# A change to a kernel

A Trainium2 kernel in Tile for eight cores. Each change is traced through the code before it is run; then its result is given, and at the end why.

## The inputs

From the reference program:

~~~python
D_MODEL = 1024
BATCH = 1
SEQ = 512
DEPTH = 2
GRID_W = 64
CTX_LEN = 256
N_MIXERS = 2
N_ATTN_LAYERS = (DEPTH + 1) // 2
N_SSM_LAYERS = DEPTH // 2
HEAD_DIM = 128
N_HEADS = D_MODEL // HEAD_DIM
N_KV_HEADS = 2
KV_REP = N_HEADS // N_KV_HEADS
Q_BLOCK = 128
ROPE_THETA = 10000.0
SSM_GROUP = 16
SSM_GROUPS = D_MODEL // SSM_GROUP
SSM_STATE = 64
STEP_MIN = 1e-3
STEP_MAX = 1e-1
D_FF = 2816
CONV_W = 3
N_MOD = 6
EPS = 1e-6
kernel_name = "hybrid_attn_s5_convffn_dit"
~~~

The reference program's inputs, by name, type and shape, before any split over the cores:

~~~text
x: bfloat16 [1, 512, 1024]
c: bfloat16 [1, 1024]
ctx: bfloat16 [1, 256, 1024]
c_ctx: bfloat16 [1024]
w_mod: bfloat16 [2, 1024, 6144]
b_mod: bfloat16 [2, 6144]
g_pre_mix: bfloat16 [2, 1024]
g_post_mix: bfloat16 [2, 1024]
g_pre_ffn: bfloat16 [2, 1024]
g_post_ffn: bfloat16 [2, 1024]
w_qkv: bfloat16 [1, 1024, 1536]
q_norm_g: bfloat16 [1, 128]
k_norm_g: bfloat16 [1, 128]
w_o: bfloat16 [1, 1024, 1024]
ssm_lambda_re: bfloat16 [1, 2, 64, 64]
ssm_lambda_im: bfloat16 [1, 2, 64, 64]
ssm_log_step: bfloat16 [1, 2, 64]
ssm_b_re: bfloat16 [1, 2, 64, 64, 16]
ssm_b_im: bfloat16 [1, 2, 64, 64, 16]
ssm_c_re: bfloat16 [1, 2, 64, 16, 64]
ssm_c_im: bfloat16 [1, 2, 64, 16, 64]
ssm_d: bfloat16 [1, 1024]
w_glu_a: bfloat16 [1, 1024, 1024]
w_glu_b: bfloat16 [1, 1024, 1024]
w_up: bfloat16 [2, 1024, 5632]
conv_w: bfloat16 [2, 3, 5632]
conv_b: bfloat16 [2, 5632]
w_down: bfloat16 [2, 2816, 1024]
~~~

## The kernel

This version passes the check below. Parts that the changes do not touch are left out, as marked.

~~~python
import math
import numpy as np
import concourse.bass as bass
from concourse import mybir
F32 = mybir.dt.float32
F16 = mybir.dt.float16
BF = mybir.dt.bfloat16
I32 = mybir.dt.int32
ACT = mybir.ActivationFunctionType
ALU = mybir.AluOpType
AX = mybir.AxisListType
GROUPS = [list(range(8))]
CORES = ("core_a", "core_b", "hbm")
EPS = 1e-6
KT = 8
NCTX, NLAT = 32, 64
FW = (128, 128, 96)
CTX, LAT = 0, 1
NS = (NCTX, NLAT)
def input_shard_spec():
    return {
        "c": (None, CORES),
        "c_ctx": (CORES,),
        "w_mod": (None, CORES, None),
# ... lines 25 to 56 left out
class K:
    def __init__(self, tc, ins, out):
        self.tc, self.nc, self.ins, self.out = tc, tc.nc, ins, out
# ... lines 60 to 62 left out
        self.pl, self.uid_mm = None, 0
        self.L = None
        self.parts = ((0, 3), (3, 6), (6, 8))
    def sync(self, inst, other):
        self.tc.add_manual_dep(
            inst.ins, other.ins.name,
            mybir.DependencyInfo(mybir.DependencyClass.Sync, mybir.DependencyReason.DATA), reason="gate")
    def table(self, name):
        self.nc.scalar.preload_act_table_set(name)
    def act(self, out, in_, func, **kw):
        return self.nc.scalar.activation(out, in_, func, **kw)
    def t(self, shape, dt, name, tag=None, pool=None, **kw):
        self.uid += 1
        pool = pool or self.sb
        return pool.tile(shape, dt, name=f"{name}_{self.uid}", tag=tag or f"{name}_{self.uid}", **kw)
# ... lines 78 to 83 left out
    def ps(self):
        self.uid += 1
        if self.pl is not None and self.uid_mm % 7 >= 3:
            p = self.pl.tile([128, 512], F32, name=f"mx_{self.uid}", tag="mx", bufs=4)
        else:
            p = self.pp.tile([128, 512], F32, name=f"mm_{self.uid}", tag="mm", bufs=3)
        self.uid_mm += 1
        return p
# ... lines 92 to 94 left out
    def psx(self):
        self.uid += 1
        return self.pp.tile([128, 512], F32, name=f"pre_{self.uid}", tag="pre", bufs=1)
    def psk(self):
        return self.ps()
    def coll(self, out, in_, kind, pat):
        with self.tc.collective(replica_groups=GROUPS, shared_outs=[out], sems=1) as cc:
            (r,) = cc.sems
            i = cc.remote_dma_broadcast_einops(out, in_, remote_sem=r, **{kind: pat})
            cc.wait_inc(r, i, acquire=[out])
    def block(self, outs):
        return self.tc.collective(replica_groups=GROUPS, shared_outs=outs, sems=len(outs))
    def send(self, cc, i, out, in_, kind):
        pat = {"repeat": "R p f -> S p R f", "rearrange": "R p S f -> S p R f"}[kind]
        n = cc.remote_dma_broadcast_einops(out, in_, remote_sem=cc.sems[i], **{kind: pat})
        cc.wait_inc(cc.sems[i], n, acquire=[out])
    def warm(self, n):
        p = self.psx()
        for _ in range(n):
            self.nc.tensor.matmul(p[:], lhsT=self.ones[:], rhs=self.wtile[:], start=True, stop=True)
    def allgather(self, out, in_):
        self.coll(out, in_, "repeat", "R p f -> S p R f")
    def alltoall(self, out, in_):
        self.coll(out, in_, "rearrange", "R p S f -> S p R f")
# ... lines 119 to 122 left out
    def run(self):
        tc, nc = self.tc, self.nc
        E = mybir.EngineType
        with tc.sbuf_pool(name="sb", bufs=1) as self.sb, tc.sbuf_pool(name="rot", bufs=2) as self.rot_pool, \
                tc.psum_pool(name="pp", bufs=1) as self.pp, \
                tc.manual_schedule(engines={E.PE, E.DVE, E.Activation, E.SP, E.Pool}):
          with tc.sbuf_pool(name="early", bufs=1) as self.E, tc.psum_pool(name="pe", bufs=1) as self.pe:
            self.setup()
            self.entry()
            self.qkv()
            V, P = nc.vector, nc.gpsimd
# ... lines 134 to 143 stand in the diff
            self.weights_sum(1)
            next(self.bc)
            self.wo(LAT, 1)
            bl = self.boundary(LAT, self.pwo[LAT], self.PM[0, 0], self.G[0, 1], self.S[0, 1], 0, cc, 2)
# ... lines 148 to 155 stand in the diff
            self.load_down(0, gate)
            self.conv_cols()
            upc = self.ffn_up(0, CTX)
            next(upc)
            next(bl)
            self.drain(bl)
            block.__exit__(None, None, None)
            self.mod_copy()
            self.mod_gather()
            self.weights_sum(2)
            self.pool_products(2)
            self.table("silu_and_others")
          with tc.sbuf_pool(name="late", bufs=1, reuse_waits="tile") as self.L, \
                  tc.psum_pool(name="pl", bufs=1, reuse_waits="tile") as self.pl:
            self.U = self.t([64, 8, 2, 16, 8], F16, "U", pool=self.L)
            P.memset(self.U[:].rearrange("p a b c d -> p (a b c d)"), 0.0)
            self.drain(upc)
            up = self.ffn_up(0, LAT)
            next(up)
            self.drain(self.ffn_down(0, CTX))
            self.mod_finish()
# ... lines 177 to 203 stand in the diff
            self.kernel(5, 0)
            next(el)
            self.table("gelu_apprx_tanh_and_others")
            self.kernel(6, 0)
            self.drain(el)
            self.kernel(7, 0)
            self.toeplitz()
            for b in range(2, 4):
                for r in range(2):
                    self.turn_weights(b, r)
            self.ssm()
            self.table("abs_reciprocal_sqrt_and_small")
            self.glu_end()
            self.table("silu_and_others")
            self.warm(10)
            self.drain(self.ffn_up(1, LAT))
            self.table("abs_reciprocal_sqrt_and_small")
            self.drain(self.ffn_down(1, LAT))
            self.warm(5)
            self.drain(self.ffn_end(1, LAT))
    def drain(self, g):
        for _ in g:
            pass
    def load(self, out, in_, gate=None, eng=None):
        d = (eng or self.nc.sync).dma_start(out=out, in_=in_)
        if gate is not None:
            self.sync(d, gate)
# ... lines 231 to 236 stand in the diff
        self.H = H = (slice(0, 64), slice(64, 128))
        aq, gq = nc.scalar, nc.gpsimd
        self.ones = t([128, 128], BF, "ones")
        nc.vector.memset(self.ones[:], 1.0)
        self.wtile = t([128, 512], BF, "wtile")
        nc.vector.memset(self.wtile[:], 0.0)
        self.eps = t([128, 3], F32, "eps")
        for i, v in enumerate((EPS, 4 * EPS, math.pi / 2)):
            nc.vector.memset(self.eps[:, i:i + 1], v)
        self.vr3 = t([16, 352], BF, "vr3", pool=self.E)
# ... lines 247 to 255 stand in the diff
        for d in range(2):
            for i, nm in enumerate(("ssm_lambda_im", "ssm_lambda_re")):
                self.load(self.lam[H[d], 1 - i, :], ins[nm][0][d].rearrange("g n -> n g"), eng=gq)
        for d in range(2):
            self.load(self.lst[H[d], :], ins["ssm_log_step"][0][d:d + 1, :].to_broadcast([64, 8]), eng=aq)
        self.c16 = t([128, 352], F16, "c16")
        self.load(self.c16[:], k16[:, 0:352])
        xo = t([96, 1024], BF, "xo", pool=self.E)
        self.xo = [xo[64:96, :], xo[0:64, :]]
        for s, nm in ((LAT, "x"), (CTX, "ctx")):
            self.load(self.xo[s], ins[nm][0][bass.ds(pid * NS[s], NS[s]), :])
        self.load(self.c32[:], k32[:])
        vr1 = t([112, 128], BF, "vr1", pool=self.E)
        self.load(vr1[0:96, :], ins["b_mod"].rearrange("l (m p) -> (l m) p", p=128))
        self.load(vr1[96:112, :], ins["g_pre_mix"].rearrange("l (k p) -> (l k) p", p=128))
        vr2 = t([51, 128], BF, "vr2", pool=self.E)
        self.ident, self.rotm, self.perm = (self.c16[:, a:b] for a, b in ((0, 128), (128, 256), (256, 352)))
        self.rope = t([128, 1024], F16, "rope", pool=self.E)
        self.cos, self.sin = self.rope[:, 0:512], self.rope[:, 512:1024]
# ... lines 275 to 285 left out
    def columns_late(self):
        nc = self.nc
        p = self.psx()
# ... lines 289 to 293 left out
        self.gd = self.gT[:, 66:67]
    def g(self, kind, l):
        o = 16 * kind + 8 * l
        return self.gT[:, o:o + 8]
    def load_qk(self, gate):
        ins, t, pid = self.ins, self.t, self.pid
        self.wqkv = t([128, KT, 3, 128], BF, "wqkv", pool=self.E)
        wq = ins["w_qkv"][0].rearrange("(k p) n -> p k n", p=128)
        kv = (pid // 4) * 128
        for i, o in ((1, kv + 1024), (0, pid * 128)):
            self.load(self.wqkv[:, :, i, :], wq[:, :, bass.ds(o, 128)], gate)
# ... lines 305 to 311 stand in the diff
        for j, nm in enumerate(("q_norm_g", "k_norm_g", "ssm_d")):
            self.load(vr2[48 + j:49 + j, :], ins[nm][:, :], gate)
        for h in range(2):
# ... lines 315 to 320 stand in the diff
                self.load(self.raw[self.H[d], i], self.ins[("ssm_b_re", "ssm_b_im")[i]][0][d].rearrange("g n c -> n g c"), eng=self.nc.gpsimd)
    def bulk(self, gate):
        nc, ins, t, pid, H = self.nc, self.ins, self.t, self.pid, self.H
        self.load(self.rope[:], self.k16[:, 352:], gate)
        self.load(self.wmb[:], ins["w_mod"][0][:, 2048:6144], gate)
        self.wo_w = t([128, 8, 1024], BF, "wo", tag="w16")
        src = ins["w_o"][0].rearrange("(k p) n -> p k n", p=128)
        for h in range(2):
            self.load(self.wo_w[:, 4 * h:4 * h + 4], src[:, 4 * h:4 * h + 4], gate)
        self.wu, self.wd = [], []
        self.load_up(0, gate)
        self.load_mod(gate, 0)
    def load_mod(self, gate, part):
        ins, t = self.ins, self.t
        if part == 0:
            self.wm1 = []
        for tag, a, b in ((("wma", 0, 2048), ("ut1", 5120, 6144)), (("wd", 2048, 5120),))[part]:
            tile = t([128, b - a], BF, "wmt", tag=tag)
            self.load(tile[:], ins["w_mod"][1][:, a:b], gate)
            self.wm1.append((tile, a, b))
    def load_ffn(self, l, gate):
        self.load_up(l, gate)
        self.load_down(l, gate)
    def load_up(self, l, gate):
        ins, t, pid = self.ins, self.t, self.pid
        wu = t([128, KT, 2, 352], BF, "wu", tag="wu")
        src = ins["w_up"][l].rearrange("(k p) n -> p k n", p=128)
        for h in (1, 0):
            self.load(wu[:, :, h, :], src[:, :, bass.ds(pid * 352 + 2816 * h, 352)], gate)
        self.wu.append(wu)
    def load_down(self, l, gate):
        ins, t = self.ins, self.t
        wd = t([128, 3, 1024], BF, "wd", tag="wd")
        self.load(wd[:, 0:2, :], ins["w_down"][l][0:256, :].rearrange("(k p) n -> p k n", p=128), gate)
        self.load(wd[0:96, 2, :], ins["w_down"][l][256:352, :], gate)
        self.wd.append(wd)
    def conv_cols(self):
        nc = self.nc
        self.cv = self.t([128, 48], F32, "cv")
        p = self.ps()
        for ft in range(3):
            w = FW[ft]
            nc.tensor.matmul(p[0:w, 16 * ft:16 * ft + 16], lhsT=self.vr3[:, 128 * ft:128 * ft + w], rhs=self.ident[0:16, 0:16], start=True, stop=True)
        nc.vector.tensor_copy(self.cv[:, 0:32], p[:, 0:32])
        nc.vector.tensor_copy(self.cv[0:96, 32:48], p[0:96, 32:48])
    def entry(self):
        nc, t, H = self.nc, self.t, self.H
        V = nc.vector
        self.raw = t([128, 2, 8, 16], BF, "raw")
        self.crow = t([128, 2, 2, 64], BF, "crow")
# ... lines 371 to 377 stand in the diff
        dt = t([128, 8], F32, "dt", pool=self.E)
        W = t([128, 3, 8], F32, "ssw", pool=self.E)
        self.warm(8)
        self.mod_gemv(0, 0, 2, [(self.wma, 0, 2048)])
        g = self.mod_send()
        self.load_qk(g)
        self.act(dt[:], self.lst[:], ACT.Exp)
        V.tensor_mul(W[:, 0], self.lam[:, 0], dt[:])
        V.scalar_tensor_tensor(W[:, 1], self.lam[:, 1], 1.0 / (2 * math.pi), dt[:], ALU.mult, ALU.mult)
        self.reduce_turns(W[:, 1], W[:, 1], 8)
        self.reduce_turns(W[:, 2], W[:, 1], 8, 16.0)
        rbs, xr, px = [], [], []
        for s in range(2):
            n = NS[s]
            p = self.ps()
            o = (64, 0)[s]
            for k in range(KT):
                nc.tensor.matmul(p[:, k * n:(k + 1) * n], lhsT=self.xo[s][:, 128 * k:128 * k + 128], rhs=self.ident[o:o + n, o:o + n], start=True, stop=True)
            px.append(p)
        sqs = [self.rt([128, KT * n], BF, "bsq%d" % n) for n in NS]
        for s in range(2):
            self.act(sqs[s][:], px[s][:, 0:KT * NS[s]], ACT.Square)
        for s in range(2):
            rbs.append(self.stat(sqs[s], NS[s]))
# ... lines 402 to 405 left out
        mag = self.mag = t([128, 8, 34], F32, "mag")
        ang = self.ang = t([128, 2, 8, 82], F32, "ang")
        f0, f1 = (ang[:, i].rearrange("p b c -> p (b c)") for i in range(2))
        nc.gpsimd.tensor_tensor(mag[:], b(0, 34), c(0, 34), ALU.mult)
        self.load_raw()
        V.tensor_tensor(ang[:, 0, :, 0:34], b(1, 34), c(0, 34), ALU.mult)
        V.tensor_tensor(ang[:, 0, :, 34:82], b(2, 48), c(34, 48), ALU.mult)
        self.S_rot, self.C_rot = ang[:, 0, :, 34:82], ang[:, 1, :, 34:82]
        k = self.t([128, 656], F32, "pk", pool=self.E)[:]
        for s in range(2):
            n = NS[s]
# ... lines 417 to 425 stand in the diff
        self.table("silu_and_others")
        for s in range(2):
            self.act(self.x[s][:], px[s][:, 0:KT * NS[s]], ACT.Identity)
        self.mod_finish()
        G, S = self.G[0, 0], self.S[0, 0]
        self.ev = [self.ev_tiles(s) for s in range(2)]
        with self.block([a[:] for e in self.ev for a in e]) as cc:
            for s in range(2):
                n = NS[s]
                v3 = lambda a: a.rearrange("p (k n) -> p k n", n=n)
                bk = lambda a: a[:, s, :].unsqueeze(2).to_broadcast([128, KT, n])
                h = t([128, KT, n], F16, "h", tag="h%d" % s, bufs=2)
# ... lines 438 to 452 stand in the diff
        pv = p[:, 0:(m1 - m0) * 16].rearrange("p (c s) -> p c s", s=2)
        for c in range((m1 - m0) * 8):
            o = (m0 * 8 + c) * 128
            w, a = next((w, a) for w, a, b in wm if a <= o < b)
            nc.tensor.matmul(pv[:, c, :], lhsT=w[:, o - a:o - a + 128], rhs=self.silu[:], start=True, stop=True)
        self.pend = (l, m0, m1, pv)
    def mod_copy(self):
        l, m0, m1, pv = self.pend
        mine = self.t([128, 2, (m1 - m0) * 8], F32, "modp")
        cp = self.nc.vector.tensor_copy(mine[:], pv.rearrange("p c s -> p s c"))
        self.pend = (l, m0, m1, mine)
# ... lines 464 to 494 left out
    def pre_vec(self, l, i):
        nc = self.nc
        g = self.G[l, i] = self.t([128, 2, 8], F32, "G")
        for s in range(2):
            nc.vector.scalar_tensor_tensor(g[:, s], self.modT[:, l, s, 3 * i + 1, :], 1.0, self.g(2 * i, l), ALU.add, ALU.mult)
        self.S[l, i] = self.modT[:, l, :, 3 * i, :]
# ... lines 501 to 508 left out
    def qkv(self):
        nc, t = self.nc, self.t
        self.qT, self.kT = [None, None], [None, None]
        self.v = t([128, 6, 128], BF, "v", pool=self.E)
        def proj(s, which, p, ks=range(KT)):
            n = NS[s]
            for k in ks:
                i = nc.tensor.matmul(p[:, 0:8 * n].rearrange("p (r n) -> p r n", n=n), lhsT=self.wqkv[:, k, which, :], rhs=self.evk(s, k), start=(k == 0), stop=(k == KT - 1))
            return i
        vt = t([128, 768], BF, "vt", pool=self.E)
        def values(s):
            p = self.ps()
            proj(s, 2, p)
            o, w = (0, 256) if s == CTX else (256, 512)
            self.act(vt[:, o:o + w], p[:, 0:w], ACT.Identity)
        def turn_values(a, b, e):
            p = self.ps()
# ... lines 526 to 528 left out
        def square(p):
            sq = self.rt([128, 512], BF, "sq", self.E)
            self.act(sq[:], p, ACT.Square)
            return sq
        def stat(sq):
            p2 = self.ps()
            nc.tensor.matmul(p2[:], lhsT=self.ones[:], rhs=sq[:], start=True, stop=True)
            rb = self.e2([128, 512], F32)
            self.rsqrt(rb[:], p2[:], 1.0 / 128)
            return rb
        def norm(p, which, rb, N):
            qn = t([128, N], F16, "qn", pool=self.E)
            nc.vector.scalar_tensor_tensor(qn[:], p, self.gq[:, which:which + 1], rb, ALU.mult, ALU.mult)
            return qn
        def rope(qn):
            p3 = self.ps()
            nc.tensor.matmul(p3[:], lhsT=self.rotm, rhs=qn[:], start=True, stop=True)
            a = self.rt([128, 512], F16, "ra", self.E)
            b = self.rt([128, 512], F16, "rbb", self.E)
            nc.vector.tensor_mul(a[:], qn[:], self.cos)
            nc.vector.tensor_mul(b[:], p3[:], self.sin)
            q = t([128, 512], F16, "qr", pool=self.E)
            nc.vector.tensor_add(q[:], a[:], b[:])
            return q
        def diag(m):
            nc.vector.reciprocal(m[:, 2:3], m[:, 1:2])
            dg = self.rt([128, 128], F16, "dgp", self.E)
            nc.vector.tensor_scalar(dg[:], self.ident, m[:, 2:3], None, ALU.mult)
            return dg
        def soften(pr, m, p):
            self.act(pr, p, ACT.Exp, bias=m[:, 0:1], accum_out=m[:, 1:2])
        send = [t([128, 8, n], BF, "os", pool=self.E) for n in NS]
        self.orecv = [t([128, 8, n], BF, "or") for n in NS]
        every = self.mod_slots(0, 2, 6)
# ... lines 563 to 568 stand in the diff
        next(bx)
        pc = self.ps()
        self.bulk(proj(CTX, 1, pc[:, 0:256]))
        proj(CTX, 0, pc[:, 256:512])
        sc = square(pc[:, 0:512])
        pl = [self.ps2(), self.ps2()]
        proj(LAT, 1, pl[0][:, 0:512], range(0, 4))
        self.columns_late()
        rc = stat(sc)
        proj(LAT, 1, pl[0][:, 0:512], range(4, 8))
        sk = square(pl[0][:, 0:512])
        proj(LAT, 0, pl[1][:, 0:512], range(0, 4))
        rk = stat(sk)
        proj(LAT, 0, pl[1][:, 0:512], range(4, 8))
        self.kT[CTX] = norm(pc[:, 0:256], 1, rc[:, 0:256], 256)
        self.qT[CTX] = norm(pc[:, 256:512], 0, rc[:, 256:512], 256)
# ... lines 585 to 593 stand in the diff
        psc = self.psx()
        mc = [self.rt([128, 3], F32, "mxc", self.E) for _ in range(2)]
        cs = [slice(256 * i, 256 * i + 256) for i in range(2)]
        prc = t([128, 512], F16, "prc", pool=self.E)
        for i in range(2):
            nc.tensor.matmul(psc[:, cs[i]], lhsT=self.qT[CTX][:, 128 * i:128 * i + 128], rhs=self.kT[CTX][:], start=True, stop=True)
        qn = norm(pl[1][:, 0:512], 0, rq[:], 512)
        pv = self.ps()
        proj(LAT, 2, pv, range(0, 2))
        self.qT[LAT] = rope(qn)
        proj(LAT, 2, pv, range(2, 6))
# ... lines 605 to 610 left out
        def scores(i):
            q = self.qT[LAT][:, 128 * i:128 * i + 128]
            p = sp[i] = self.ps2()
            nc.tensor.matmul(p[:, 256:512], lhsT=q, rhs=self.kT[CTX][:], start=True, stop=True)
            nc.tensor.matmul(p[:, 512:1024], lhsT=q, rhs=self.kT[LAT][:], start=True, stop=True)
# ... lines 616 to 618 left out
        def turn(i, dg):
            pts[i] = [self.ps(), self.ps()]
            for j in range(6):
                nc.tensor.matmul(pts[i][j // 3][:, 128 * (j % 3):128 * (j % 3) + 128], lhsT=prs[i][:, 128 * j:128 * j + 128], rhs=dg[:], start=True, stop=True)
        def turn_ctx():
            p = self.ps()
# ... lines 625 to 627 left out
        def mix_ctx(pt):
            pTc = t([128, 4, 128], F16, "pTc", pool=self.E)
            self.act(pTc[:].rearrange("p a b -> p (a b)"), pt[:], ACT.Identity)
            p = self.psx()
# ... lines 632 to 635 left out
        def leave_ctx(p):
            self.act(send[CTX][:].rearrange("p a b -> p (a b)"), p[:, 0:256], ACT.Identity)
            self.send(cc, 1, self.orecv[CTX][:], send[CTX][:], "rearrange")
        def copy_out(i, j):
            if i not in pTs:
                pTs[i] = self.rt([128, 6, 128], F16, "pT", self.E)
            self.evac(j, pTs[i][:, 3 * j:3 * j + 3, :].rearrange("p a b -> p (a b)"), pts[i][j][:, 0:384])
        def mix(i):
            p = po[i] = self.psx()
            for kt in range(6):
                nc.tensor.matmul(p[:, 0:128], lhsT=self.v[:, kt, :], rhs=pTs[i][:, kt, :], start=(kt == 0), stop=(kt == 5))
        def leave(i):
            return self.act(send[LAT][:, 2 * i:2 * i + 2, :].rearrange("p a b -> p (a b)"), po[i][:, 0:128], ACT.Identity)
        pTs, po = {}, {}
        def tile(i):
            pr = prs[i] = self.rt([128, 768], F16, "pr", self.E)
# ... lines 652 to 656 left out
        proj(LAT, 2, pv, range(6, 8))
        tile(0)
        self.act(vt[:, 256:768], pv[:], ACT.Identity)
        self.mod_gemv(0, 2, 6, [(self.wmb, 2048, 6144)])
# ... lines 661 to 664 left out
        self.send(cc, 0, every[:], self.mine(), "repeat")
# ... lines 666 to 670 left out
        for i in range(1, 6):
# ... lines 672 to 696 left out
            if i == 3:
                self.drain(bx)
                self.pwo = [[], []]
                self.wo(CTX, 0)
        self.send(cc, 2, self.orecv[LAT][:], send[LAT][:], "rearrange")
        block.__exit__(None, None, None)
        self.wo(CTX, 1)
        self.table("abs_reciprocal_sqrt_and_small")
        self.mod_finish()
    def wo(self, s, half):
        nc = self.nc
        n = NS[s]
        p = self.ps()
        for i in range(4):
            m = 4 * half + i
            for k in range(KT):
                nc.tensor.matmul(p[:, i * n:(i + 1) * n], lhsT=self.wo_w[:, k, 128 * m:128 * m + 128], rhs=self.orecv[s][:, k, :], start=(k == 0), stop=(k == KT - 1))
        self.pwo[s].append((p[:, 0:4 * n], 4 * half, 4 * half + 4))
    def stat(self, sq, n, eps=0):
        nc = self.nc
        p = self.ps()
        for k in range(KT):
            nc.tensor.matmul(p[:, 0:n], lhsT=self.ones[:], rhs=sq[:, k * n:(k + 1) * n], start=(k == 0), stop=(k == KT - 1))
        rb = self.rt([128, n], BF, "rstd%d" % n)
        self.rsqrt(rb[:], p[:, 0:n], 1.0 / 1024, eps)
        return rb
    def post(self, s, zs, PM, eps):
        nc = self.nc
        n = NS[s]
        v3 = lambda a: a.rearrange("p (k n) -> p k n", n=n)
# ... lines 727 to 742 stand in the diff
        yield 1
    def boundary(self, s, zs, PM, G, S, eps, cc=None, first=0):
        nc, t = self.nc, self.t
        n = NS[s]
        v3 = lambda a: a.rearrange("p (k n) -> p k n", n=n)
        parts = [slice(0, 4), slice(4, 8)] if s == LAT else [slice(0, 8)]
        bk = lambda a, ks: a[:, s, ks].unsqueeze(2).to_broadcast([128, ks.stop - ks.start, n])
        bt = lambda a, ks: a.unsqueeze(1).to_broadcast([128, ks.stop - ks.start, n])
        yield from self.post(s, zs, PM, eps)
        zm, rb = self.zm, self.rb
        xn = t([128, KT * n], F32, "xn", tag="x%d" % s, bufs=2)
        sq2 = self.rt([128, KT * n], BF, "bsq%d" % n)
        for ks in parts:
            c = slice(ks.start * n, ks.stop * n)
            nc.vector.tensor_tensor(v3(zm[:, c]), v3(zm[:, c]), bt(rb[:], ks), ALU.mult)
# ... lines 758 to 760 left out
        yield 1
        xg = self.rt([128, KT * n], BF, "zm%d" % n)
        nc.vector.tensor_tensor(v3(xg[:]), v3(xn[:]), bk(G, slice(0, 8)), ALU.mult)
        rb2 = self.stat(sq2, n)
        yield 1
        self.h = h = t([128, KT, n], F16, "h", tag="h%d" % s, bufs=2)
        for i, ks in enumerate([slice(0, 4), slice(4, 8)] if cc else [slice(0, 8)]):
            x3 = v3(xg[:])[:, ks]
            nc.vector.tensor_tensor(x3, x3, bt(rb2[:], ks), ALU.mult)
            self.hgate = nc.vector.tensor_tensor(h[:, ks], x3, bk(S, ks), ALU.add)
            if cc:
                self.send_h(cc, first + i, s, i, h)
    def ev_tiles(self, s):
        return [self.t([128, 8, 4 * NS[s]], F16, "ev", tag="ev%d%d" % (s, i)) for i in range(2)]
    def evk(self, s, k):
        return self.ev[s][k // 4][:].rearrange("p r (k n) -> p r k n", n=NS[s])[:, :, k % 4, :]
    def send_h(self, cc, i, s, half, h):
        self.send(cc, i, self.ev[s][half][:], h[:, 4 * half:4 * half + 4, :].rearrange("p k n -> p (k n)"), "repeat")
    def ffn_up(self, l, s):
        nc, t = self.nc, self.t
        n = NS[s]
# ... lines 782 to 784 left out
        def gate(ft, ys):
            w = FW[ft]
            eng = nc.gpsimd if s == LAT and ft < 2 else nc.vector
# ... lines 788 to 790 left out
        for ft in range(3):
# ... lines 792 to 795 left out
            def mm(h, ks):
                if h not in pp:
                    pp[h] = self.ps()
                for k in ks:
                    i = nc.tensor.matmul(pp[h][0:w, 0:N].rearrange("p (r n) -> p r n", n=n), lhsT=self.wu[l][:, k, h, 128 * ft:128 * ft + w], rhs=self.evk(s, k), start=(k == 0), stop=(k == KT - 1))
                    if l == 0 and s == LAT and (ft, h) in ((0, 0), (2, 1)) and k == 0:
                        self.late_loads(i, ft)
            if ft == 0:
                mm(1, range(4))
                mm(0, range(4))
                if l == 0 and s == CTX:
                    yield "first"
            for h in (1, 0):
                mm(h, range(4 if ft == 0 else 0, KT))
# ... lines 810 to 813 left out
                nc.vector.scalar_tensor_tensor(y[0:w, 1:N], p[0:w, 0:N - 1], col(3 * l), y[0:w, 1:N], ALU.mult, ALU.add)
                nc.vector.scalar_tensor_tensor(y[0:w, 0:N - 1], p[0:w, 1:N], col(3 * l + 2), y[0:w, 0:N - 1], ALU.mult, ALU.add)
                ys.append(y)
                if ft and h == 1:
                    gate(ft - 1, prev)
            prev = ys
            if ft < 2:
                yield ft
        gate(2, prev)
    def late_loads(self, gate, ft):
        if ft == 0:
            self.wg = []
        nm, kw = (("w_glu_b", dict(pool=self.L)), ("w_glu_a", dict(tag="w16")))[ft // 2]
        w = self.t([128, 8, 1024], BF, "wg", **kw)
        src = self.ins[nm][0].rearrange("(k p) n -> p k n", p=128)
# ... lines 829 to 835 stand in the diff
        parts = self.parts
        rec = [t([128, 8, (b - a) * n], BF, "dr", tag="dr%d%d" % (s, i), pool=self.L) for i, (a, b) in enumerate(parts)]
        snd = [t([128, 8, b - a, n], BF, "ds", tag="ds%d" % i, pool=self.L) for i, (a, b) in enumerate(parts)]
        p = {}
        def mm(m, fts):
            if m not in p:
                p[m] = self.ps()
            for ft in fts:
                w = FW[ft]
                nc.tensor.matmul(p[m][:, 0:N], lhsT=self.wd[l][0:w, ft, 128 * m:128 * m + 128], rhs=self.ut[s][0:w, ft, :], start=(ft == 0), stop=(ft == 2))
            if 2 in fts:
                self.evac(1 if s == CTX else m + 1, snd[m // 3][:, :, m % 3, :], p[m][:, 0:N].rearrange("p (r n) -> p r n", n=n))
# ... lines 848 to 854 stand in the diff
            yield 0
            for i, (a, b) in enumerate(parts):
# ... lines 857 to 862 stand in the diff
        def total(i, a, b):
            def f():
                p = self.ps()
                for r in range(8):
                    nc.tensor.matmul(p[:, 0:(b - a) * n], lhsT=self.ident, rhs=self.rec[s][i][:, r, :], start=(r == 0), stop=(r == 7))
                return p[:, 0:(b - a) * n]
# ... lines 869 to 881 stand in the diff
        zm, rb = self.zm, self.rb
        xb = self.rt([128, KT * n], BF, "bsq%d" % n)
        allx = [t([64, 8, 512], BF, "allx", tag=tg) for tg in ("w16", "wm")]
        out = self.out[0].rearrange("(r t) d -> t r d", r=8)
        with self.block([a[:] for a in allx]) as cc:
            for half in range(2):
                h = slice(256 * half, 256 * half + 256)
                nc.vector.tensor_tensor(v3(zm[:, h]), v3(zm[:, h]), rb[:].unsqueeze(1).to_broadcast([128, 4, n]), ALU.mult)
                nc.vector.tensor_add(xb[:, h], self.x[s][:, h], zm[:, h])
                p = self.ps()
                for k in range(4):
# ... lines 893 to 896 left out
                self.send(cc, half, allx[half][:], fin[:], "repeat")
        for half in range(2):
            nc.sync.dma_start(out=out[:, :, 512 * half:512 * half + 512], in_=allx[half][:])
    def reduce_turns(self, out, in_, w, m=1.0):
        V = self.nc.vector
        k = self.t([128, w], F32, "pk", pool=self.E)[:]
        if m == 1.0:
            V.tensor_scalar(k, in_, 12582912.0, 12582912.0, ALU.add, ALU.subtract)
        else:
            V.tensor_scalar(k, in_, m, 12582912.0, ALU.mult, ALU.add)
            V.tensor_scalar(k, k, 12582912.0, None, ALU.subtract)
        V.scalar_tensor_tensor(out, in_, m, k, ALU.mult, ALU.subtract)
    def pole_powers(self):
        nc, t, H = self.nc, self.t, self.H
        V = nc.vector
        PW = self.PW = t([128, 2, 8, 34], F32, "PW")
        V.tensor_mul(PW[:, 0], self.mag[:], self.ang[:, 1, :, 0:34])
        V.tensor_mul(PW[:, 1], self.mag[:], self.ang[:, 0, :, 0:34])
        f = self.f = t([128, 8, 8], F32, "ff")
        a_re, a_im, den, nr, fr, fi, t1, t2 = (f[:, i] for i in range(8))
        for d in range(2):
            V.tensor_copy(f[H[d], 0:2], PW[H[d], :, :, (1, 16)[d]])
        lre, lim = self.lam[:, 0], self.lam[:, 1]
        V.tensor_mul(t1, lre, lre)
        V.tensor_mul(t2, lim, lim)
        V.tensor_scalar(nr, a_re, -1.0, None, ALU.add)
        V.tensor_add(den, t1, t2)
        V.tensor_mul(t1, nr, lre)
        V.reciprocal(den, den)
        V.tensor_mul(t2, a_im, lim)
        V.tensor_mul(fi, a_im, lre)
        V.tensor_add(fr, t1, t2)
        V.tensor_mul(t1, nr, lim)
        V.tensor_mul(fr, fr, den)
        V.tensor_sub(fi, fi, t1)
        V.tensor_mul(fi, fi, den)
    def input_matrix(self):
        t, raw, H = self.t, self.raw, self.H
        V = self.nc.vector
        bx = self.rt([128, 2, 2, 8, 16], F32, "y0")
        BX = self.BX = t([128, 2, 2, 8, 16], F16, "BX")
# ... lines 938 to 940 left out
        yield
        V.tensor_sub(BX[:, 0, 0], bx[:, 0, 0], bx[:, 1, 1])
        V.tensor_add(BX[:, 0, 1], bx[:, 0, 1], bx[:, 1, 0])
        yield
        V.tensor_copy(BX[:, 1, 1], BX[:, 0, 0])
        V.tensor_scalar(BX[:, 1, 0], BX[:, 0, 1], -1.0, None, ALU.mult)
        yield
        BZ = self.BZ = t([128, 2, 2, 8, 16], F16, "BZ")
# ... lines 949 to 951 left out
    def output_matrix(self):
        nc = self.nc
        CX = self.CX = self.t([128, 2, 2, 8, 16], F16, "CX")
        p = self.psx()
# ... lines 956 to 959 left out
        self.Kall = self.t([16, 31, 8, 16], F16, "Kall")
        self.Wc = self.t([128, 2, 8, 18, 16], F16, "Wc")
        self.WT = self.t([128, 2, 8, 2, 128], F16, "WT")
        self.q = {}
    def products(self, eng, b, w):
# ... lines 965 to 968 left out
        for i in range(2):
            x, pw = X[:, i, r][:, gs, :], self.PW[:, i, gs, a:a + n]
            if w < 2:
                q = self.t([128, 2, 18, 16], F16, "q", tag="q", bufs=16)
                eng.tensor_tensor(q[:], x.unsqueeze(2).to_broadcast([128, 2, n, 16]), pw.unsqueeze(3).to_broadcast([128, 2, n, 16]), ALU.mult)
            else:
                q = self.t([128, 2, 2, 16, 8], F16, "q", tag="q", bufs=16)
                for h in range(2):
                    eng.tensor_tensor(q[:, :, h], x.unsqueeze(3).to_broadcast([128, 2, 16, 8]), pw[:, :, 8 * h:8 * h + 8].unsqueeze(2).to_broadcast([128, 2, 16, 8]), ALU.mult)
            self.q[b, w].append(q)
    def pool_products(self, n):
        for _ in range(n):
            self.products(self.nc.gpsimd, *self.todo.pop(0))
    def weights_sum(self, b):
        for r in range(2):
            q = self.q[b, r]
            self.nc.vector.tensor_tensor(self.Wc[:, r, 2 * b:2 * b + 2], q[0][:], q[1][:], ALU.add)
    def turn_weights(self, b, r):
        p = self.psk()
        q = self.q[b, 2 + r]
        for g in range(2):
            for h in range(2):
                for i in range(2):
                    self.nc.tensor.matmul(p[:, 128 * (2 * g + h):128 * (2 * g + h) + 128], lhsT=q[i][:, g, h].rearrange("p a b -> p (a b)"), rhs=self.ident, start=(i == 0), stop=(i == 1))
        self.evac(1 if b < 2 else r, self.WT[:, r, 2 * b:2 * b + 2].rearrange("p a b c -> p (a b c)"), p[:])
    def kernel(self, g, e=1):
        p = self.psk()
        for lo, hi, terms in ((0, 240, ((1, 32),)), (240, 256, ((1, 272), (0, 0))), (256, 496, ((0, 16),))):
            mm = [(d, o, r) for d, o in terms for r in range(2)]
            for i, (d, o, r) in enumerate(mm):
                self.nc.tensor.matmul(p[0:16, lo:hi], lhsT=self.BZ[:, d, r, g, :], rhs=self.Wc[:, r, g].rearrange("p a b -> p (a b)")[:, o:o + hi - lo], start=(i == 0), stop=(i == len(mm) - 1))
        self.evac(1 - e, self.Kall[:, :, g, :], p[0:16, 0:496].rearrange("p (a b) -> p a b", b=16))
    def scan_coefficients(self):
        V, H = self.nc.vector, self.H
# ... lines 1003 to 1008 left out
    def toeplitz(self):
        M = [self.t([128, 2048], F16, "ev", tag="ev1%d" % h) for h in range(2)]
        self.M = [m[:].rearrange("p (t g c) -> p t g c", t=16, g=8) for m in M]
        K = self.Kall[:]
        for h in range(2):
            win = bass.AP(K.tensor, K.offset + (15 - 8 * h) * 128, [K.ap[0], [-128, 8], [1, 2048]])
            self.load(M[h][:], win)
    def ssm(self):
        nc, t, H = self.nc, self.t, self.H
        V = nc.vector
        uc, ul = (u[:].rearrange("p a b -> p (a b)") for u in self.u)
        U = self.U
        e = 0
        for u, q in ((uc, slice(0, 16)), (ul, slice(32, 64))):
            u3 = u.rearrange("p (q j) -> p q j", j=16)
            for jb in range(4):
                p = self.ps()
# ... lines 1026 to 1031 left out
        ub = t([128, 8, 2, 96], F16, "ub", tag="dr10", pool=self.L)
        for gb in range(4):
            p = self.ps()
# ... lines 1035 to 1039 left out
        Y = t([32, 16, 8, 16], BF, "Y", tag="wma")
        St = t([128, 2, 8, 32], F16, "St", pool=self.L)
        pv = []
        for b in range(2):
            p = self.ps()
# ... lines 1045 to 1050 left out
            pv.append(p)
        po = [self.ps() for _ in range(4)]
# ... lines 1053 to 1065 left out
        def unturn(ga, gb):
            gg = self.rt([128, 2, 4, 48], F32, "sl")
            V.tensor_tensor(gg[:, 0], ga[:, 0], gb[:, 1], ALU.add)
            V.tensor_tensor(gg[:, 1], ga[:, 1], gb[:, 0], ALU.subtract)
            return gg
        def scan(b, gg):
            hs[b] = self.rt([128, 2, 4, 48], F32, "hs", self.L)
            V.tensor_tensor_scan(fl(hs[b][:]), fl(self.D0[:, b]), fl(gg[:]), 0.0, ALU.mult, ALU.add)
        def turned(b):
            gs = slice(4 * b, 4 * b + 4)
            ha, hb = (self.rt([128, 2, 4, 32], F32, "h%d" % i, self.L) for i in range(2))
# ... lines 1077 to 1083 left out
        def states(b, ha, hb):
            gs = slice(4 * b, 4 * b + 4)
            for r, op in ((0, ALU.subtract), (1, ALU.add)):
# ... lines 1087 to 1096 left out
        vs = self.rt([128, 2, 4, 48], F32, "hs", self.L)
# ... lines 1098 to 1115 left out
        py = self.ps()
# ... lines 1117 to 1120 left out
        for i in range(2):
            h = slice(256 * i, 256 * i + 256)
            qs = slice(16 * i, 16 * i + 16)
            V.scalar_tensor_tensor(yt[:, h].rearrange("p (q j) -> p q j", j=16), ul[:, h].rearrange("p (q j) -> p q j", j=16), self.gd, py[:].rearrange("p (j q) -> p q j", q=32)[:, qs], ALU.mult, ALU.add)
            self.act(gs[:].rearrange("p a b -> p (a b)")[:, h], yt[:, h], ACT.Gelu_apprx_tanh)
        gr = self.rt([128, 8, 64], BF, "zm64")
        self.alltoall(gr[:], gs[:])
        self.warm(6)
        def glu(p, w, ms):
            for i, m in enumerate(ms):
                for k in range(KT):
                    nc.tensor.matmul(p[:, 64 * i:64 * i + 64], lhsT=w[:, k, 128 * m:128 * m + 128], rhs=gr[:, k, :], start=(k == 0), stop=(k == KT - 1))
            return p
        pb = glu(self.ps(), self.wg[1], range(8))
# ... lines 1135 to 1137 left out
        for i in range(2):
            pa = glu(self.ps(), self.wg[0], range(4 * i, 4 * i + 4))
            z = self.rt([128, 256], F32, "y%d" % i)
            V.scalar_tensor_tensor(z[:], th[:, 256 * i:256 * i + 256], 1.0, pa[:, 0:256], ALU.add, ALU.mult)
            self.z2.append((z[:], 4 * i, 4 * i + 4))
    def glu_end(self):
        self.ev[LAT] = self.ev_tiles(LAT)
        with self.block([a[:] for a in self.ev[LAT]]) as cc:
            self.drain(self.boundary(LAT, self.z2, self.PM[1, 0], self.G[1, 1], self.S[1, 1], 1, cc, 0))
def kernel(tc, ins, outs):
    K(tc, ins, outs[0]).run()
~~~

## The check

Each version is built for the chip and then run in the instruction-level simulator with its race detector on. The run must end, and the outputs must be finite and agree with the reference within bounds. A version can fail by a data race, a semaphore race, a deadlock, NaN or inf, wrong values, a read of memory that it has not written, or a refusal by the build. The simulator fills memory that was never written with NaN and refuses most reads of bytes that still belong to an earlier tile. Tile gives a tile its slot at its first write; tiles of one tag take their slots in the order in which the code first writes them, while other ready work may be reordered; a deadlock over slots is found when the kernel is built.

## Change 1, to the kernel above

~~~diff
--- before.py
+++ after.py
@@ -134,10 +134,10 @@
             self.ev = [self.ev_tiles(s) for s in range(2)]
             block = self.block([a[:] for e in self.ev for a in e])
             cc = block.__enter__()
+            self.weights_sum(0)
             self.bc = self.boundary(CTX, self.pwo[CTX], self.PM[0, 0], self.G[0, 1], self.S[0, 1], 0, cc, 0)
             self.pool_products(4)
             next(self.bc)
-            self.weights_sum(0)
             next(self.bc)
             self.wo(LAT, 0)
             next(self.bc)
@@ -148,8 +148,8 @@
             self.drain(self.bc)
             gate = self.hgate
             next(bl)
+            next(bl)
             self.turn_weights(0, 0)
-            next(bl)
             self.turn_weights(0, 1)
             next(bl)
             self.mod_gemv(1, 0, 6, self.wm1)
@@ -177,27 +177,32 @@
             self.weights_sum(3)
             self.scan_coefficients()
             self.drain(up)
-            self.table("abs_reciprocal_sqrt_and_small")
-            down = self.ffn_down(0, LAT)
-            next(down)
-            self.kernel(0, 0)
-            self.drain(down)
             ec = self.ffn_end(0, CTX)
             next(ec)
             next(ec)
+            self.table("abs_reciprocal_sqrt_and_small")
+            uc = self.t([128, 8, NCTX], F16, "u", pool=self.L)
+            down = self.ffn_down(0, LAT, uc)
+            next(down)
             next(ec)
+            next(ec)
+            next(down)
+            next(ec)
+            next(down)
+            self.drain(ec)
+            self.send(self.cc, 3, uc[:], self.h[:], "rearrange")
+            self.u = [uc]
+            self.drain(down)
             self.turn_weights(1, 0)
-            next(ec)
+            self.turn_weights(1, 1)
+            self.kernel(0, 0)
             self.kernel(1)
-            next(ec)
-            self.turn_weights(1, 1)
-            self.drain(ec)
+            self.kernel(2, 0)
             self.pool_products(2)
             el = self.ffn_end(0, LAT)
             next(el)
             next(el)
             next(el)
-            self.kernel(2, 0)
             self.kernel(3, 0)
             next(el)
             self.kernel(4, 0)
@@ -231,6 +236,10 @@
         return d
     def setup(self):
         nc, ins, t = self.nc, self.ins, self.t
+        self.table("silu_and_others")
+        self.wma = t([128, 2048], BF, "wma", tag="wma")
+        self.wmb = t([128, 4096], BF, "wmb", tag="wm")
+        self.load(self.wma[:], ins["w_mod"][0][:, 0:2048])
         self.pid = pid = nc.sync.partition_id()
         n16, n32 = _consts()
         k16, k32 = nc.inline_tensor(n16, name="k16"), nc.inline_tensor(n32, name="k32")
@@ -247,9 +256,6 @@
         self.cvec = t([128, 2], BF, "cvec")
         self.load(self.cvec[:, 0:1], ins["c_ctx"].rearrange("(p f) -> p f", f=1), eng=aq)
         self.load(self.cvec[:, 1:2], ins["c"].rearrange("o (p f) -> p (o f)", f=1), eng=aq)
-        self.wma = t([128, 2048], BF, "wma", tag="wma")
-        self.wmb = t([128, 4096], BF, "wmb", tag="wm")
-        self.load(self.wma[:], ins["w_mod"][0][:, 0:2048])
         self.lst = t([128, 8], BF, "lst")
         self.lam = t([128, 2, 8], BF, "lam")
         self.c32 = t([128, n32.shape[1]], F32, "c32", pool=self.E)
@@ -305,7 +311,6 @@
         for i in range(2):
             for d in range(2):
                 self.load(self.crow[:, i, d, :], ins[("ssm_c_re", "ssm_c_im")[i]][0][d].rearrange("g c n -> (g c) n"), gate)
-        self.load(self.wqkv[:, :, 2, :], wq[:, :, bass.ds(kv + 1280, 128)], gate)
         vr2, vr3 = self.vr2, self.vr3
         for j, nm in enumerate(("g_post_mix", "g_pre_ffn", "g_post_ffn")):
             self.load(vr2[16 * j:16 * j + 16, :], ins[nm].rearrange("l (k p) -> (l k) p", p=128), gate)
@@ -315,6 +320,9 @@
             cols = bass.ds(pid * 352 + 2816 * h, 352)
             self.load(vr3[8 * h:8 * h + 6, :], ins["conv_w"].rearrange("l t f -> (l t) f")[:, cols], gate)
             self.load(vr3[8 * h + 6:8 * h + 8, :], ins["conv_b"][:, cols], gate)
+    def load_v(self, gate):
+        wq = self.ins["w_qkv"][0].rearrange("(k p) n -> p k n", p=128)
+        self.load(self.wqkv[:, :, 2, :], wq[:, :, bass.ds((self.pid // 4) * 128 + 1280, 128)], gate)
     def load_raw(self):
         for i in range(2):
             for d in range(2):
@@ -371,7 +379,6 @@
         self.modT = t([128, 2, 2, 6, 8], F32, "modT")
         self.G, self.S, self.PM = {}, {}, {}
         self.ev = [None, None]
-        self.table("silu_and_others")
         silu = self.silu = t([128, 2], F16, "silu")
         self.act(silu[:], self.cvec[:], ACT.Silu)
         self.table("natural_log_exp_and_others")
@@ -417,9 +424,6 @@
             a = self.rt([128, KT * n], F16, "zm%d" % n)
             V.tensor_tensor(a[:].rearrange("p (k n) -> p k n", n=n), px[s][:, 0:KT * n].rearrange("p (k n) -> p k n", n=n), rbs[s][:].unsqueeze(1).to_broadcast([128, KT, n]), ALU.mult)
             xr.append(a)
-            if s == 0:
-                V.tensor_scalar(k, f0, 12582912.0, 12582912.0, ALU.add, ALU.subtract)
-        V.tensor_sub(f0, f0, k)
         self.columns_copy()
         self.x = [t([128, KT * n], F32, "x0", tag="x%d" % s, bufs=2) for s, n in enumerate(NS)]
         self.act(mag[:], mag[:], ACT.Exp)
@@ -438,15 +442,17 @@
                 for half in range(2):
                     ks = slice(4 * half, 4 * half + 4)
                     V.tensor_tensor(v3(xr[s][:])[:, ks], v3(xr[s][:])[:, ks], bk(G)[:, ks], ALU.mult)
-                    V.tensor_tensor(h[:, ks], v3(xr[s][:])[:, ks], bk(S)[:, ks], ALU.add)
+                    hop = V.tensor_tensor(h[:, ks], v3(xr[s][:])[:, ks], bk(S)[:, ks], ALU.add)
                     self.send_h(cc, 2 * s + half, s, half, h)
+        self.load_v(hop)
+        V.tensor_scalar(k, f0, 12582912.0, 12582912.0, ALU.add, ALU.subtract)
+        V.tensor_sub(f0, f0, k)
         inside = 2 * math.pi * (1.0 - 4e-7)
         self.act(f1, f0, ACT.Abs)
         self.act(f0, f0, ACT.Sin, scale=inside)
         self.act(f1, f1, ACT.Sin, scale=-inside, bias=self.eps[:, 2:3])
         self.table("abs_reciprocal_sqrt_and_small")
         self.two_step = False
-        self.pole_powers()
     def mod_gemv(self, l, m0, m1, wm, p=None):
         nc = self.nc
         p = p or self.psx()
@@ -563,6 +569,7 @@
         block = self.block([every[:], self.orecv[CTX][:], self.orecv[LAT][:]])
         cc = block.__enter__()
         self.output_matrix()
+        self.pole_powers()
         self.todo = [(b, w) for b in range(4) for w in range(4)]
         self.pool_products(2)
         bx = self.input_matrix()
@@ -585,9 +592,9 @@
         next(bx)
         sq = square(pl[1][:, 0:512])
         kn = norm(pl[0][:, 0:512], 1, rk[:], 512)
+        self.kT[LAT] = rope(kn)
         rq = stat(sq)
         self.table("exp_and_others")
-        self.kT[LAT] = rope(kn)
         values(CTX)
         next(bx)
         self.pool_products(2)
@@ -727,16 +734,23 @@
         sq = self.rt([128, KT * n], BF, "bsq%d" % n)
         zm = self.rt([128, KT * n], BF, "zm%d" % n)
         p = None
+        behind = []
+        def stat():
+            a, b = behind.pop(0)
+            for k in range(a, b):
+                nc.tensor.matmul(p[:, 0:n], lhsT=self.ones[:], rhs=sq[:, k * n:(k + 1) * n], start=(k == 0), stop=(k == KT - 1))
         for i, (z, a, b) in enumerate(zs):
             z = z() if callable(z) else z
             c = slice(a * n, b * n)
             self.act(sq[:, c], z, ACT.Square)
             nc.vector.tensor_tensor(v3(zm[:, c]), v3(z), PM[:, s, a:b].unsqueeze(2).to_broadcast([128, b - a, n]), ALU.mult)
-            if i == len(zs) - 1:
-                yield 1
             p = p or self.ps()
-            for k in range(a, b):
-                nc.tensor.matmul(p[:, 0:n], lhsT=self.ones[:], rhs=sq[:, k * n:(k + 1) * n], start=(k == 0), stop=(k == KT - 1))
+            if len(behind) and s == LAT:
+                stat()
+            behind.append((a, b))
+        yield 1
+        while behind:
+            stat()
         rb = self.rt([128, n], BF, "rstd%d" % n)
         self.rsqrt(rb[:], p[:, 0:n], 1.0 / 1024, eps)
         self.zm, self.rb = zm, rb
@@ -829,7 +843,7 @@
         for h in range(2):
             self.load(w[:, 4 * h:4 * h + 4], src[:, 4 * h:4 * h + 4], gate)
         self.wg.insert(0, w)
-    def ffn_down(self, l, s):
+    def ffn_down(self, l, s, extra=None):
         nc, t = self.nc, self.t
         n = NS[s]
         N = 8 * n
@@ -848,7 +862,8 @@
         if s == CTX:
             self.rec = {}
         self.rec[s] = rec
-        with self.block([r[:] for r in rec]) as cc:
+        with self.block([r[:] for r in rec] + ([] if extra is None else [extra[:]])) as cc:
+            self.cc = cc
             for ft in range(2):
                 for m in range(6):
                     mm(m, (ft,))
@@ -857,6 +872,8 @@
                 for m in range(a, b):
                     mm(m, (2,) if m < 6 else (0, 1, 2))
                 self.send(cc, i, rec[i][:], snd[i][:].rearrange("p r m n -> p r (m n)"), "rearrange")
+                if extra is not None and i < 2:
+                    yield 0
     def ffn_end(self, l, s):
         nc, t = self.nc, self.t
         n = NS[s]
@@ -869,13 +886,12 @@
             return f, a, b
         zs = [total(i, a, b) for i, (a, b) in enumerate(self.parts)]
         if l == 0:
-            if s == CTX:
-                self.u = []
             yield 0
             yield from self.boundary(s, zs, self.PM[0, 1], self.G[1, 0], self.S[1, 0], 0)
-            u = t([128, 8, n], F16, "u", pool=self.L)
-            self.alltoall(u[:], self.h[:])
-            self.u.append(u)
+            if s == LAT:
+                u = t([128, 8, n], F16, "u", pool=self.L)
+                self.alltoall(u[:], self.h[:])
+                self.u.append(u)
             return
         v3 = lambda a: a.rearrange("p (k n) -> p k n", n=n)
         self.drain(self.post(s, zs, self.PM[1, 1], 0))
~~~

### Trace

1. Hunks in order.
- `weights_sum(0)` moves ahead of `pool_products(4)` (tag q).
- One `next(bl)` moves ahead of `turn_weights(0, 0)` (PSUM tag mm).
- `ffn_end(0, CTX)` starts before `ffn_down(0, LAT, uc)`, and the two interleave. `uc` is sent on semaphore index 3 of that block. `kernel(0,0)`, `kernel(2,0)` and the `turn_weights(1, *)` calls move.
- The silu table and the `wma`/`wmb` tiles move to the head of `setup`.
- The third slice of `wqkv` moves into `load_v(hop)`.
- The turn reduction of `f0` moves after the h sends; `pole_powers` moves into `qkv`.
- `rope(kn)` moves ahead of `stat(sq)`.
- `post` delays its sum matmuls through `behind`.
- `ffn_down` gains an extra output and two yields.
- `ffn_end` makes `u` only for LAT.

2. `weights_sum(0)` reads `q[0,0]` and `q[0,1]`. `todo` starts (0,0),(0,1), and the `pool_products(2)` in `qkv` pops exactly these. The bytes are written before the read. Freeing them earlier only helps the 16 slots of tag q.

3. Does the later `turn_weights(1, *)` starve tag q? `weights_sum(3)` needs the products at indices 12 and 13, so 14 products precede it. The three earlier sums free six and `turn_weights(0, *)` frees two. That leaves 6 products, 12 of 16 slots. The last `pool_products(2)` still follows `turn_weights(1, *)`. No stall.

4. `post` yields once after the loop and once at its end (`yield 1` after `self.zm, self.rb`). `boundary` adds two. The counts for `bl` are unchanged: two nexts, then one, then the one after `next(upc)`, then the drain. `bc` is drained before `bl` begins, so `self.zm` and `self.rb` are not mixed. For LAT, `stat()` pops (0,4) then (4,8), so k runs 0 to 7 and `start` comes first. Before `pl` exists, two `pwo` banks plus p fill the three mm slots; the Square and PM readers free the first two without needing p. This closes.

5. Is `uc` complete and legal? The block has `sems=len(outs)`, 3 + 1 = 4, so index 3 exists. `self.cc = cc` runs at the first `next(down)`, before the send. `self.h` is CTX's h after `drain(ec)`, and the LAT boundary of `ffn_end(0, LAT)` has not started. `wait_inc(..., acquire=[uc])` orders the arrival. `self.u = [uc]` precedes the LAT append, so `uc, ul` unpack in order in `ssm`.

6. `load_v(hop)`: the slice `[:, :, 2, :]` has no reader until `values(CTX)`, which is later. `pole_powers` reads `mag` after its Exp and `ang` after Sin, and precedes `pool_products(2)`, which reads `PW`. `k` and `f0` are E tiles defined earlier. Lines 956 to 959 of `output_matrix` are left out, so whether they touch `PW` cannot be seen. The printed names there are `CX`, a psx bank, `Kall`, `Wc`, `WT` and `q`.

7. Tables: Square in `next(ec)` runs under the silu set. The Trainium skill on ScalarE says cheap functions appear in every set as filler, but does not list Square by name among them. The rsqrt runs at the third `next(ec)`, after its table call. No fault shown.

8. PSUM during the interleave. `ps()` picks the tag by `uid_mm % 7`: residues 0 to 2 give mm (3 slots), 3 to 6 give mx (4 slots), so there are 7 slots in all. Let p of CTX's `post` be call j. The second `next(ec)` calls z0 = j-1, p = j, z1 = j+1, z2 = j+2. For CTX, `if len(behind) and s == LAT` never holds, so p is not written before the yield.

9. `next(down)` then runs `for ft in range(2): for m in range(6)`: six `ps()` calls, j+3 to j+8, each written with `start` at ft 0. None can be released, because ft 2 and the `evac` come only at the next `next(down)`. Their residues are j+3, j+4, j+5, j+6, j, j+1: all but j+2.

10. The third `next(ec)` now writes p first, by `while behind: stat()`. p has the tag of residue j, while the one free slot has the tag of residue j+2. If the tags agree (j mod 7 in 0, 3, 4), p gets a slot. If they differ (1, 2, 5, 6), every slot of p's tag is held by down tiles whose last matmuls follow p in code. In the earlier order, only `kernel(0,0)` came between, the seventh consecutive call, which always had its own slot.

11. Value of j, counted from the printed calls. `entry`: px 2, stat 2 = 4. `qkv`: pc, rc, rk, rq, values, pv and two ropes = 8; four `turn` calls of two = 8; `turn_ctx` 1; `wo(CTX)` 2. Running total 23, plus T calls of `turn_values`, whose call sites are left out. Then `wo(LAT)` 2, bc 2, bl 2, `conv_cols` 1, `turn_weights(0, *)` 2, `ffn_up` 6 + 6, `ffn_down` CTX 8 = 29. z0 has index 52 + T and p 53 + T.

12. T: one bank holds four 128-column tiles, and `vt` is filled in two pieces, tiles 0 to 1 and 2 to 5. Two calls cover it, giving j = 55, residue 6. The down tiles then take residues 2, 3, 4, 5, 6, 0: all four mx slots and two of the mm slots. p needs mx. With T = 3, j = 56, residue 0, and p would fit. The count depends on left-out call sites, and other left-out lines could also call `ps()`.

13. Can order save it? The run is under `manual_schedule` with PE listed, so PE follows code order as the kernel gives it: the ft 2 matmuls come after p's. In the T = 2 case, p waits for an mx slot, the mx slots wait for those ft 2 matmuls, and these sit behind p on PE. That is a slot cycle which the build finds.

14. Remaining places: rb2's `ps()` is call j+9, residue j+2, after m0 to m2 have been evacuated; free. m6 and m7 come after all evacuations of parts 0 and 1. The moved `wma` load has no reader before `mod_gemv`. The rope for `kn` uses ordinary rotation, with `pc` already read by both CTX norms.

15. Weighing: every data and semaphore path closes on the printed lines. The open place is p of CTX's delayed `post` against the six open banks of `ffn_down(0, LAT)`. Four of seven residues lock, and the plain count gives a locking one, though left-out calls could shift it. The forecast is a slot deadlock at build, held with moderate confidence.

Verdict before the run: it deadlocks (chance of passing: 44 in 100).

### Result

The version deadlocked.

~~~text
concourse.bass_interp.DeadlockException: Deadlock detected!
Tile mx_279_1405 (needed by I-1456, InstMatmult from kernel.py::741) is waiting for a slot of tag 'mx' of pool 'pl' (bufs=4); all of that tag's slots are held by mx_290_1440, mx_291_1442, mx_292_1444, mx_293_1446.
If the tiles on a line above must be live at the same time, raise bufs= for their tag or give some of them another tag.
Core 0, ins I-1457, InstMatmult from kernel.py::741 deadlocked waiting for instruction I-1456, InstMatmult from kernel.py::741 to start in instruction I-1457
Core 0, ins I-1458, InstMatmult from kernel.py::741 deadlocked waiting for instruction I-1457, InstMatmult from kernel.py::741 to start in instruction I-1458
Core 0, ins I-1465, InstActivation from kernel.py::73 deadlocked waiting for instruction I-1463, InstMatmult from kernel.py::741 to complete in instruction I-1465
Core 0, ins I-1468, InstTensorTensor from kernel.py::771 deadlocked waiting for instruction I-1465, InstActivation from kernel.py::73 to complete in instruction I-1468
Core 0, ins I-1469, InstTensorTensor from kernel.py::772 deadlocked waiting for instruction I-1468, InstTensorTen
~~~

## Trying a fix

Steps 8 to 13 found this fault, with T = 2. The bank `mx_279_1405` is p of CTX's `post`; the holders `mx_290_1440` to `mx_293_1446` are the four mx banks among the six that `ffn_down(0, LAT, uc)` opens. Writing p earlier would not do, for those six need all four mx slots. Its `ps()` call must be adjacent to theirs.

~~~diff
--- before.py
+++ after.py
@@ -737,4 +737,6 @@
         behind = []
         def stat():
+            nonlocal p
+            p = p or self.ps()
             a, b = behind.pop(0)
             for k in range(a, b):
@@ -745,5 +747,4 @@
             self.act(sq[:, c], z, ACT.Square)
             nc.vector.tensor_tensor(v3(zm[:, c]), v3(z), PM[:, s, a:b].unsqueeze(2).to_broadcast([128, b - a, n]), ALU.mult)
-            p = p or self.ps()
             if len(behind) and s == LAT:
                 stat()
~~~

The bank is now drawn at its first matmul. The six down banks and p are then seven consecutive calls, which fit three mm and four mx slots at any residue. The bank for `rb2` takes the tag of m0's bank, evacuated before. LAT's call only swaps with z1's. What remains is a second fault hidden by the build's stop: a race in the moved loads, the extra send of `uc`, or a table. The printed lines show none. Chance of passing: 77 in 100.

The patched version passed the check.

The run confirms that the late draw of p closes the slot cycle for the check; the patched version was not run on a chip. The patch cures the fault, adds no ordering line and keeps the delayed sums of `post`. The cause's "must be adjacent to theirs" is too strong: a bank of another tag, such as `psx()` gives, would not need mx either. "Writing p earlier would not do" holds only while some of p's sums stay behind the yield; with all of them ahead of it, p's rsqrt could free the bank without waiting for the six. T = 2 was a guess at left-out call sites; the first message fits the whole count but does not show T by itself.

## Why change 1 failed

A tile takes its slot at its first write, as the check's text says, so a bank first written when others of its tag hold all of that tag's slots must not be what their release waits for. Here PE follows code order, and the ft 2 matmuls that lead to the release of the six banks stand behind p's sums. In the passing kernel `self.drain(down)` ran before `ec` started, so all six banks had been evacuated before p was needed.

On a chip. The build stops while the instructions are being ordered, so no program exists and nothing reaches a chip.

The trace in hindsight. At least two details are false, and neither of those changes the forecast. Step 6 calls `f0` an E tile, but it is a view of `ang`, which is made without `pool=` and so lies in `sb`; `k` is in E. Step 9 puts all the ft 2 work at the next `next(down)`, but m 3 to 5 get theirs one `next(down)` later. Steps 8 to 13 decided it.

Step 12 guessed T from left-out call sites, and step 11 counted the `turn` and `turn_ctx` calls whose sites are also left out; the message confirms that sum only modulo 7. The alternative T = 3 with all else equal is excluded. Step 7 left open whether Square is in the silu set; the patched version passed with this order, which shows only that it does no harm in the simulator. No second fault showed.

To carry over. When two generators are interleaved and an accumulator's first write is moved past a yield, list which tiles of its tag are first written in between and whether their release is queued behind that accumulator. Where tags rotate by a call counter, count the calls to learn which tag it gets.
